# A change to a kernel

A Trainium2 kernel in raw Bass. Each change is traced through the code before it is run; then its result is given, and at the end why.

## The inputs

From the reference program:

~~~python
D_MODEL = 1024
BATCH = 1
SEQ = 512
DEPTH = 1
DEC_BATCH = 8
DEC_SEQ = 1
PAST_LEN = 4096
PAGE_SIZE = 128
D_MIX = D_MODEL
D_SSM = D_MIX // 2
D_GMLP = D_MIX - D_SSM
SSM_GROUP = 16
N_SSM_GROUPS = D_SSM // SSM_GROUP
SSM_STATE = 64
CHUNK = 128
N_GMLP_HEADS = 4
GMLP_HEAD = D_GMLP // N_GMLP_HEADS
N_EXPERT_GROUPS = 4
EXPERTS_PER_GROUP = 8
N_EXPERTS = N_EXPERT_GROUPS * EXPERTS_PER_GROUP
TOP_K_INNER = 2
D_EXPERT = D_MODEL // 2
D_IN = 2 * D_SSM + 2 * D_GMLP
EPS = 1e-6
DT_MIN = 1e-3
DT_MAX = 1e-1
kernel_name = 'hymba_s5_gmlp_hmoe_step'
~~~

The reference program's inputs, by name, type and shape:

~~~text
x_prompt: float32 [1, 512, 1024]
x_sample: float32 [8, 1, 1024]
state_ssm_re: float32 [1, 8, 32, 64]
state_ssm_im: float32 [1, 8, 32, 64]
norm1_g: float32 [1, 1024]
w_in: float32 [1, 1024, 2048]
lam_re: float32 [1, 32, 64]
lam_im: float32 [1, 32, 64]
log_dt: float32 [1, 32]
ssm_b_re: float32 [1, 32, 64, 16]
ssm_b_im: float32 [1, 32, 64, 16]
ssm_c_re: float32 [1, 32, 16, 64]
ssm_c_im: float32 [1, 32, 16, 64]
ssm_d: float32 [1, 32, 16]
gmlp_norm_g: float32 [1, 4, 128]
gmlp_w_s: float32 [1, 4, 128, 128]
gmlp_b_s: float32 [1, 4, 128]
out_norm_ssm_g: float32 [1, 512]
out_norm_gmlp_g: float32 [1, 512]
w_out: float32 [1, 1024, 1024]
norm2_g: float32 [1, 1024]
w_router_group: float32 [1, 1024, 4]
b_router_group: float32 [1, 4]
w_router_expert: float32 [1, 1024, 32]
b_router_expert: float32 [1, 32]
w_gate: float32 [1, 32, 1024, 512]
w_up: float32 [1, 32, 1024, 512]
w_down: float32 [1, 32, 512, 1024]
final_norm_g: float32 [1024]
~~~

## The kernel

This version passes the check below. Parts that the changes do not touch are left out, as marked.

~~~python
import itertools
import math
from contextlib import ExitStack
import concourse.bass as bass
from concourse import mybir
D = 1024
DS = 512
NP_, NS = 512, 8
NTOK = NP_ + NS
NT = 5
ROWS = [128, 128, 128, 128, NS]
KD = D // 128
NQ, NST = 16, 128
T = 4
NB = NP_ // T
UC = NB + 2 * NS
YC = NB + NS
HC = YC + 1
HALF = NTOK // 2
NH = 4
NG, EPG, NE = 4, 8, 32
DE = 512
# ... lines 23 to 31 left out
MAGIC = 12582912.0
# ... lines 33 to 36 left out
def build(nc, a, o):
# ... lines 38 to 40 left out
    with ctx:
        def sb(name, shape, dt=f32):
            return ctx.enter_context(nc.sbuf_tensor(name, shape, dt))
        def sem(name):
            return ctx.enter_context(nc.semaphore(name))
        hn2_d = nc.dram_tensor("hn2_d", (NTOK, D), f32, kind="Internal").ap()
        y2_d = nc.dram_tensor("y2_d", (2 * NTOK, D), f32, kind="Internal").ap()
        mem = sb("mem", [128, ARENA + 24928])
# ... lines 49 to 55 left out
        def at_word(at, *shape):
            n = math.prod(shape)
            v = mem[:, at:at + n]
            names = "abcde"[:len(shape)]
            if len(shape) == 1:
                return v
            return v.rearrange(f"p ({' '.join(names)}) -> p {' '.join(names)}",
                               **dict(zip(names, shape)))
        def view(at, *shape):
            return at_word(ARENA + at, *shape)
        QT = at_word(0, NQ, 2, 160)
        MT = at_word(5120, NQ, 128)
        U = at_word(7168, NQ, UC)
        H = at_word(9472, 2, NQ, HC)
        PTst = at_word(9472, NQ, 2, T, 32)
        T4 = at_word(13856, 2, 4, 512)
        prod1 = at_word(13856, NQ, T, 16)
        prod2 = at_word(15136, NQ, T, 16)
# ... lines 74 to 79 left out
        CT = at_word(17440, 2, NQ, 16)
        xTg = at_word(17952, KD, NTOK)
        PT = at_word(17952, NQ, 2, NST)
        uT = at_word(17952, 4, NTOK)
        vb = at_word(22112, 4, DS)
        sT = at_word(22112, 4, NTOK)
# ... lines 86 to 92 stand in the diff
        dec = at_word(46144, 4, NB)
        gmg = at_word(46656, DS)
        rrow = at_word(46656, NTOK)
        WT = at_word(47176, NH, 128)
        Lp = at_word(47688, 2, NQ, 5)
        hfin = at_word(47848, 2, NQ)
        idx = at_word(47880, NB)
        pk = at_word(48016, 344)
        bsb = at_word(48384, NH, 128)
        sc = at_word(48896, 16, NQ)
        hnew = at_word(49152, 2, NS, NQ)
        sigT = cut(0, 4, NTOK)
        vbs = cut(2080, DS)
        ones_m = cut(2592, 128)
        vsq = cut(0, 4, DS)
        vsq_s = [at_word(24192 + 128 * h, 128) for h in range(3)] + [cut(2720, 128)]
# ... lines 109 to 113 left out
        h0T = pk[:, 88:344].rearrange("p (r n q) -> p r n q", r=2, n=NS)
        vsT = sc[:, 8:10, :].rearrange("p a q -> p (a q)").rearrange("p (h n) -> p h n", h=NH)
        tsm = cut(0, 4, 512)[0:NS]
        hn2T = view(8808, KD, 128)
        hn2 = view(9832, 2, D)
        x2 = view(12288, NT, D)
# ... lines 120 to 131 left out
        epsc = tiny[:, 71:72]
        halfpi = tiny[:, 72:73]
        g2 = tiny[:, 84:92]
        st = sb("st", [128, 64])
# ... lines 136 to 144 left out
        wr = early(400, KD, 36)
# ... lines 146 to 184 left out
        psA = ctx.enter_context(nc.psum_tensor("psA", [128, 4, 512], f32))
        psB = ctx.enter_context(nc.psum_tensor("psB", [128, 4, 512], f32))
        in_k = [sem(f"in_k{k}") for k in range(KD // 2)]
        x_in = [sem(f"x_in{u}") for u in range(2)]
# ... lines 189 to 191 left out
        consts, ws_masked = sem("consts"), sem("ws_masked")
        dve_step, act_step, pool_step = sem("dve_step"), sem("act_step"), sem("pool_step")
        ms_rdy, xg_rdy, dt_rdy, ang_rdy, trig_rdy, rms_rdy, diag_rdy, rs_ps, hn_rdy = map(
            sem, "ms_rdy xg_rdy dt_rdy ang_rdy trig_rdy rms_rdy diag_rdy rs_ps hn_rdy".split())
        vb_ps, vbp_ps, vb_ev, z4_rdy, vbs_sum = map(
            sem, "vb_ps vbp_ps vb_ev z4_rdy vbs_sum".split())
        ptst_rdy, qt_rdy, turn_rdy, rot_rdy = map(sem, "ptst_rdy qt_rdy turn_rdy rot_rdy".split())
        xa_ps, ua_copied, ub_copied, pt_ps, pt_copied, m_ps, m_copied, v_ps, v_used = map(
            sem, "xa_ps ua_copied ub_copied pt_ps pt_copied m_ps m_copied v_ps v_used".split())
        ga_ps, sig_ev, gr, vbn, dec_rdy, dec_used, h_rdy, h0_rdy, hout_rdy = map(
            sem, "ga_ps sig_ev gr vbn dec_rdy dec_used h_rdy h0_rdy hout_rdy".split())
        s_ps, s_ev, ub_ps, u_ev, yb_rdy, sqb_rdy, sumb_ps, rtb_rdy, mixb_rdy = map(
            sem, "s_ps s_ev ub_ps u_ev yb_rdy sqb_rdy sumb_ps rtb_rdy mixb_rdy".split())
        y_ps, y_ev, ya_rdy, sqa_rdy, suma_ps, rta_rdy, mixa_rdy = map(
            sem, "y_ps y_ev ya_rdy sqa_rdy suma_ps rta_rdy mixa_rdy".split())
        o_ps, o_ev, o_sc = sem("o_ps"), sem("o_ev"), sem("o_sc")
        n2sq, n2rt, hn2_rdy, rest_in, x2T_ps, x2T_ev, lg_ps, lg_ev, wr_rdy, rt_rdy = map(
            sem, "n2sq n2rt hn2_rdy rest_in x2T_ps x2T_ev lg_ps lg_ev wr_rdy rt_rdy".split())
# ... lines 210 to 224 left out
        w_gu = a["w_gu"]
        w_dn = a["w_down"]
        ORDER = (0, 1, 2, 4, 3)
# ... lines 228 to 233 stand in the diff
            return ring[:, s, :].rearrange("p (k n) -> p k n", k=4)
        def by_pair(ps):
            return ps[:, :, :].rearrange("p a (b c) -> p (a b) c", c=256)
        def xsrc(t):
            return (a["x_prompt"][0, t * 128:(t + 1) * 128, :] if t < 4
                    else a["x_sample"].rearrange("b l d -> (b l) d"))
        def u_copy(ql, e, half):
            ps = (psA, psB)[half]
            src = ps[32 * ql:32 * ql + 32, :, 0:256].rearrange("p (m h) (b j) -> p j m h b", h=2, j=T)[:, 3 - e]
            dst = U[32 * e:32 * e + 32, :, NS:NS + NB].rearrange("p (x l) (h b) -> p l x h b", l=4, h=2)[:, ql, 2 * half:2 * half + 2]
            return dst, src
        U_SAMPLE = {3: 0, 0: NS + NB}
        def u_sample(ql, e, half):
            at, ps = U_SAMPLE[e], (psA, psB)[half]
            src = ps[32 * ql:32 * ql + 32, :, 256:256 + NS].rearrange("p (m h) n -> p h m n", h=2)[:, 1]
            dst = U[32 * e:32 * e + 32, :, at:at + NS].rearrange("p (x l) n -> p l x n", l=4)[:, ql, 2 * half:2 * half + 2]
            return dst, src
        own = {0: psA[:, 2:4, :], 1: psB[:, 0:2, :], 2: psB[:, 2:4, :], 3: psA[:, 2:4, :], 4: psA[:, 0:2, :]}
        def stored(eng, n, u):
            if not isinstance(n, int) or n > 0:
                eng.wait_ge(y_out[u], n * 16)
        @block.sync
        def _(sp):
# ... lines 257 to 266 stand in the diff
            sp.wait_ge(xa_ps, 4)
            unit(7, (ring[:, 7, :], a["w_ub"]))
            sp.wait_ge(ga_ps, 4)
            unit(6, (ring[:, 6, :], a["w_out"][1]))
            sp.wait_ge(vbn, NT)
            sp.dma_start(o[6].rearrange("o b l n -> (o b l) n"), vbs[0:NS]).then_inc(st_out, 16)
            sp.wait_ge(hout_rdy, 1)
            for r in range(2):
                sp.dma_start(o[2 + r], hfin[:, r]).then_inc(st_out, 16)
                sp.dma_start(o[4 + r], hnew[:, r]).then_inc(st_out, 16)
# ... lines 277 to 280 left out
            sp.wait_ge(s_ev, NH)
            sp.dma_start(g2, a["norm2_g"]).then_inc(rest_in, 16)
            sp.dma_start(brb[:, 0:NG], a["b_router_group"].to_broadcast([128, NG])).then_inc(rest_in, 16)
            sp.dma_start(brb[:, NG:], a["b_router_expert"].to_broadcast([128, NE])).then_inc(rest_in, 16)
            sp.wait_ge(mixb_rdy, 4)
            sp.dma_start(wr, a["w_router"]).then_inc(rest_in, 16)
# ... lines 287 to 292 stand in the diff
            load(2, 0)
            load(2, 1)
            sp.wait_ge(lg_ps, NT)
# ... lines 296 to 322 left out
            sp.dma_start(gfb, a["final_norm_g"].unsqueeze(0).to_broadcast([128, D])).then_inc(rest_in, 16)
            for u in range(2):
                sp.wait_ge(y_out[u], 16 * NE // 2)
            for t in LAST_ORDER:
                for c in range(2):
                    r0 = c * NTOK + t * 128
                    sp.dma_start(yin[0:ROWS[t], 2 * t + c, :], y2_d[r0:r0 + ROWS[t], :]).then_inc(y_in[t], 16)
            for n, t in enumerate(LAST_ORDER):
                sp.wait_ge(f_done, n + 1)
                dst = o[0][0, t * 128:(t + 1) * 128, :] if t < 4 else o[1].rearrange("b l d -> (b l) d")
                sp.dma_start(dst, x2[0:ROWS[t], t, :]).then_inc(f_out, 16)
            sp.wait_ge(f_out, 16 * NT)
        @block.scalar
        def _(act):
            A = nc.scalar.activation
            steps = [0]
            def link(ins):
                steps[0] += 1
                ins.then_inc(act_step, 1)
                act.wait_ge(act_step, steps[0])
            act.dma_start(pk, a["pack"]).then_inc(pk_in, 16)
            act.dma_start(Bb.rearrange("p r q h -> p (r q h)"), a["b_T"]).then_inc(b_in, 16)
            act.dma_start(CT.rearrange("p r q h -> p (r q h)"), a["c_T"]).then_inc(mid_in, 16)
            act.dma_start(WT.rearrange("p h i -> p (h i)"), a["ws_T"]).then_inc(mid_in, 16)
# ... lines 347 to 404 stand in the diff
            def decay(w):
                if w:
                    act.wait_ge(dec_used, w)
                A(dec[:, :, 1:NB], sc[:, 3, 4 * w:4 * w + 4].unsqueeze(2).to_broadcast([128, 4, NB - 1]), ACT.Copy).then_inc(dec_rdy, 1)
            act.wait_ge(consts, 2)
            decay(0)
            act.wait_ge(m_ps, 1)
            for r in range(2):
                ins = A(H[:, r, :, 0:NS], h0T[:, r].rearrange("p n q -> p q n"), ACT.Copy)
            ins.then_inc(h0_rdy, 1)
            for e in range(T):
                for j in range(4):
                    ins = A(MT[32 * e:32 * e + 32].rearrange("p (a j) n -> p j a n", j=4)[:, j, :, 32 * (3 - e):128],
                            psA[32 * j:32 * j + 32, 3, :].rearrange("p (a n) -> p a n", a=4)[:, :, 0:32 * (e + 1)], ACT.Copy)
# ... lines 419 to 424 left out
            for m in range(4):
# ... lines 426 to 428 left out
                A(uT[:, m, :].rearrange("p (a n) -> p a n", a=2), psA[:, 2 * (m % 2):2 * (m % 2) + 2, 0:HALF], ACT.Gelu).then_inc(u_ev, 1)
            for m in range(4):
                act.wait_ge(yb_rdy, m + 1)
                A(sT[:, m, :], uT[:, m, :], ACT.Square).then_inc(sqb_rdy, 1)
# ... lines 433 to 442 stand in the diff
            act.wait_ge(sumb_ps, 1)
            root_of_sums(rtb_rdy)
            for ql in range(1, 4):
                y_gelu(ql)
            for m in range(4):
                act.wait_ge(ya_rdy, m + 1)
                A(sigT[:, m, :], mixA[:, m, :], ACT.Square).then_inc(sqa_rdy, 1)
# ... lines 450 to 452 left out
            def square(n, t):
                r = ROWS[t]
# ... lines 455 to 457 left out
                A(hn2[0:r, n % 2, :], x2[0:r, t, :], ACT.Square, accum_out=ss[0:r, 0, t:t + 1]).then_inc(n2sq, 1)
                act.wait_ge(n2sq, n + 1)
                A(ss[0:r, 1, t:t + 1], ss[0:r, 0, t:t + 1], ACT.Sqrt, scale=1.0 / D, bias=epsc[0:r, :]).then_inc(n2rt, 1)
            def normed(n, t):
                r = ROWS[t]
                act.wait_ge(rt_rdy, n + 1)
                A(hn2[0:r, n % 2, :], x2[0:r, t, :], ACT.Copy, scale=ss[0:r, 3, t:t + 1]).then_inc(hn2_rdy, 1)
                act.wait_ge(hn2_rdy, n + 1)
                act.dma_start(hn2_d[t * 128:t * 128 + r, :], hn2[0:r, n % 2, :]).then_inc(hn2_out[n % 2], 16)
            def x2T_copy(n, t):
                act.wait_ge(x2T_ps, n + 1)
                r = ROWS[t]
# ... lines 470 to 476 stand in the diff
                    x2T_copy(n, n)
                normed(n, n)
            act.wait_ge(o_ps, 4)
            for g in range(4):
                ins = A(tsm[:, g, :], own[4][32 * g:32 * g + NS, 0, :], ACT.Copy)
# ... lines 482 to 491 left out
            A(fx[:, 0:1], epsc[:, :], ACT.Silu)
            act.wait_ge(xtbl_rdy, 1)
            def tile_step(s, i, u, last=False, before=True, own=False):
                ps, other = (psA, psB)[u], (psA, psB)[1 - u]
                act.wait_ge(gu_ps, s + 1)
                A(sg[64:128, u, :], ps[0:64, 1, :], ACT.Silu).then_inc(sg_rdy, 1)
# ... lines 498 to 501 left out
                with act.If(x0 < x1), act.Fori(x0, x1) as x:
# ... lines 503 to 505 left out
                    A(xhT, other[:, 2, 0:256].rearrange("p (k c) -> p k c", k=4), ACT.Copy).then_inc(xx_hTev, 1)
                    act.wait_ge(xx_dn, x + 1)
                    A(xyst[0:C, 0:512], other[0:64, 0, :], ACT.Copy).then_inc(xx_y0, 1)
                if own:
                    tail(s, i, u)
            def tail(s, n_stored, u):
                ps = (psA, psB)[u]
                act.wait_ge(hT_ps, s + 1)
                A(hT[:, u, :, :], ps[:, 2, 0:256].rearrange("p (k c) -> p k c", k=4), ACT.Copy).then_inc(hT_ev, 1)
                act.wait_ge(dn_ps, s + 1)
                stored(act, n_stored, u)
                A(yst[0:C, u, 0:512], ps[0:64, 3, :], ACT.Copy).then_inc(y0_ev, 1)
# ... lines 518 to 525 left out
            def scale_first(t):
                r = ROWS[t]
                act.wait_ge(y_in[t], 32)
                A(yin[0:r, 2 * t, :], yin[0:r, 2 * t, :], ACT.Copy, scale=cw[0:r, 0, t:t + 1]).then_inc(f_scaled, 1)
# ... lines 530 to 532 left out
            for n, t in enumerate(LAST_ORDER):
                if n + 2 < NT:
                    scale_first(LAST_ORDER[n + 2])
                r = ROWS[t]
                act.wait_ge(f_sum, n + 1)
                link(A(yin[0:r, 2 * t, :], x2[0:r, t, :], ACT.Square, accum_out=fx[0:r, t:t + 1]))
                A(ss[0:r, 2, t:t + 1], fx[0:r, t:t + 1], ACT.Sqrt, scale=1.0 / D, bias=epsc[0:r, :]).then_inc(f_rt, 1)
        @block.vector
        def _(dve):
            V = nc.vector
            steps = [0]
            def link(ins):
                steps[0] += 1
                ins.then_inc(dve_step, 1)
                dve.wait_ge(dve_step, steps[0])
            def tt(out, x, y, op):
                return V.tensor_tensor(out, x, y, op)
            def ts(out, x, s1, s2, op1, op2=None):
                return V.tensor_scalar(out, x, s1, s2, op1) if op2 is None else V.tensor_scalar(out, x, s1, s2, op1, op2)
            V.memset(epsc[:, :], EPS)
# ... lines 553 to 558 stand in the diff
            by5 = lambda v: v.unsqueeze(2).to_broadcast([128, NQ, 5])
            dve.wait_ge(pk_in, 16)
            dve.wait_ge(dt_rdy, 1)
            dve.wait_ge(consts, 1)
            tt(c[0], lr, dt, ALU.mult)
            link(tt(c[6], li, dt, ALU.mult))
            link(ts(c[7], c[6], 1.0 / TWO_PI, MAGIC, ALU.mult, ALU.add))
            link(ts(c[7], c[7], -MAGIC, None, ALU.add))
            for part in (PI2_A, PI2_B, PI2_C):
                link(V.scalar_tensor_tensor(c[6], c[7], -part, c[6], ALU.mult, ALU.add))
            link(ts(c[7], c[6], 1.0 / TWO_PI, None, ALU.mult))
            tt(pw[:, 0], by5(c[0]), e5, ALU.mult)
            link(tt(pw[:, 1], by5(c[7]), e5, ALU.mult))
            link(ts(pw[:, 2], pw[:, 1], MAGIC, None, ALU.add))
            link(ts(pw[:, 2], pw[:, 2], -MAGIC, None, ALU.add))
            link(tt(pw[:, 1], pw[:, 1], pw[:, 2], ALU.subtract))
            V.tensor_copy(c[10], pw[:, 1, :, 4]).then_inc(ang_rdy, 1)
# ... lines 576 to 585 left out
            def cmul(o_r, o_i, a_r, a_i, b_r, b_i, t1, t2):
                link(tt(t1, a_i, b_i, ALU.mult))
                link(tt(t2, a_r, b_r, ALU.mult))
                link(tt(o_r, t2, t1, ALU.subtract))
                link(tt(t1, a_r, b_i, ALU.mult))
                link(tt(t2, a_i, b_r, ALU.mult))
                link(tt(o_i, t1, t2, ALU.add))
            link(ts(c[13], P(0, 1), -1.0, None, ALU.add))
# ... lines 594 to 599 left out
            link(tt(c[8], c[8], c[9], ALU.subtract))
            link(tt(c[15], c[8], c[12], ALU.mult))
            dve.wait_ge(b_in, 16)
# ... lines 603 to 609 stand in the diff
                link(tt(prod1, Lb(0), Bx(r), ALU.mult))
                link(tt(prod2, Lb(1), Bx(1 - r), ALU.mult))
                for g in range(2):
                    h = slice(64 * g, 64 * g + 64)
                    ins = tt(PTst[h, :, r, :, 16 * g:16 * g + 16], prod1[h], prod2[h],
                             ALU.subtract if r == 0 else ALU.add)
                return ins
            link(input_map(0))
            dve.wait_ge(rms_rdy, 1)
            link(V.reciprocal(st[:, 16:21], st[:, 8:13]))
            tt(diag[0:NS, 4, 0:NS], ident[0:NS, 0:NS], st[0:NS, 20:21].to_broadcast([NS, NS]), ALU.mult)
# ... lines 621 to 646 stand in the diff
            def output_map(r):
                link(tt(prodq1, Lq(0), Cx(r), ALU.mult))
                link(tt(prodq2, Lq(1), Cx(1 - r), ALU.mult))
                for g in range(2):
                    h = slice(64 * g, 64 * g + 64)
# ... lines 652 to 657 stand in the diff
                for ql in range(2, 4):
                    V.tensor_copy(*u_copy(ql, e, 0))
# ... lines 660 to 667 stand in the diff
                r = ROWS[t]
                v = vb[:, t, :] if t < 4 else vbs[0:NS]
                for h in range(NH):
                    hs = slice(128 * h, 128 * h + 128)
# ... lines 672 to 677 stand in the diff
                    V.tensor_copy(*u_copy(ql, e, 1))
# ... lines 679 to 688 stand in the diff
                q4 = slice(4 * w, 4 * w + 4)
                B = [T4[:, w % 2, k].rearrange("p (q b) -> p q b", q=4) for k in range(4)]
                F = [T4[:, w % 2, k] for k in range(4)]
                sinb, cosb = rot[:, 0, q4], rot[:, 1, q4]
                Vr, Vi = (by_pair(psB)[:, 4 * r:4 * r + 4, 0:NB] for r in range(2))
# ... lines 694 to 698 left out
                if w == 3:
                    link(tt(vsT, by_pair(psB)[:, 7, YC:YC + 4 * NS].rearrange("p (h n) -> p h n", h=NH),
                            w00[:, :, 0:1].to_broadcast([128, NH, NS]), ALU.mult))
                    tt(vsT, vsT, w00[:, :, 1:2].to_broadcast([128, NH, NS]), ALU.add)
                for r in range(2):
                    hn = hnew[:, r, :, q4]
                    ins = tt(hn, hn, by_pair(psB)[:, 4 * r:4 * r + 4, NB:YC].rearrange("p q n -> p n q"), ALU.add)
# ... lines 706 to 715 left out
                tt(H[:, 0, q4, NS + 1:HC], B[0], B[2], ALU.subtract).then_inc(dve_step, 1)
# ... lines 717 to 723 left out
            for h in range(NH):
                dve.wait_ge(s_ps, NH)
                tt(sT[:, h, 0:NP_].rearrange("p (c i) -> p c i", c=4), psB[:, h, :].rearrange("p (c i) -> p c i", c=4),
                   bsb[:, h, :].unsqueeze(1).to_broadcast([128, 4, 128]), ALU.add).then_inc(s_ev, 1)
            link(V.tensor_copy(sT[:, :, NP_:NTOK], vsT))
            for m in range(4):
                dve.wait_ge(u_ev, m + 1)
                tt(uT[:, m, :], uT[:, m, :], sT[:, m, :], ALU.mult).then_inc(yb_rdy, 1)
            dve.wait_ge(rtb_rdy, 1)
            link(V.reciprocal(rrow, rrow))
# ... lines 734 to 740 stand in the diff
            link(V.reciprocal(rrow, rrow))
            for m in range(4):
                ins = V.scalar_tensor_tensor(mixA[:, m, :], mixA[:, m, :], gab[:, m:m + 1], rrow, ALU.mult, ALU.mult)
# ... lines 744 to 746 left out
            link(tt(wr, wr, g2.unsqueeze(2).to_broadcast([128, KD, 36]), ALU.mult))
# ... lines 748 to 770 left out
            def top_two(n, t):
# ... lines 772 to 784 left out
                mine, hit, count = (s32[0:r, k, :] for k in range(3))
# ... lines 786 to 794 left out
            def place(n, t):
# ... lines 796 to 807 left out
                tt(entry[0:r, t], oh12[0:r, t].unsqueeze(3).to_broadcast([r, 2, NE, 2]),
                   sv[0:r].unsqueeze(2).to_broadcast([r, 2, NE, 2]), ALU.mult).then_inc(slot_rdy, 1)
            for n, t in enumerate(ORDER):
                if t < 4:
                    dve.wait_ge(o_ps, n + 1)
                    dve.wait_ge(x_in[t // 3], X_ROWS[t // 3] * 16)
                    x2t = x2[:, t, :].rearrange("p (h n) -> p h n", h=2)
                    ins = tt(x2t, own[t], x2t, ALU.add)
                else:
                    dve.wait_ge(o_sc, 1)
                    dve.wait_ge(x_in[1], X_ROWS[1] * 16)
# ... lines 819 to 848 left out
            tt(ex[:, :, NG], m8[:, :, 1], m8[:, :, 0], ALU.subtract).then_inc(ex_in, 1)
# ... lines 850 to 867 left out
            tt(xentry, xoh.unsqueeze(3).to_broadcast([128, 2 * NT, NX + 1, 2]),
               vals.rearrange("p t j w -> p (t j) w").unsqueeze(2).to_broadcast([128, 2 * NT, NX + 1, 2]), ALU.mult).then_inc(xslot_rdy, 1)
            def xT_copy(s, u):
                dve.wait_ge(xgT_ps, s + 1)
                tt(xgT[:, u], (psA, psB)[u][:, 0, :].rearrange("p (k c) -> p k c", k=KD),
                   g2.unsqueeze(2).to_broadcast([128, KD, C]), ALU.mult).then_inc(xgT_ev, 1)
            def tail(s, n_stored, u):
                dve.wait_ge(dn_ps, s + 1)
                stored(dve, n_stored, u)
                V.tensor_copy(yst[0:C, u, 512:1024], (psA, psB)[u][64:128, 3, :]).then_inc(y1_ev, 1)
            def tile_step(s, i, u, last=False, before=True, own=False):
                ps, other = (psA, psB)[u], (psA, psB)[1 - u]
                dve.wait_ge(sg_rdy, s + 1)
                V.tensor_tensor(hh[0:64, u, :], sg[64:128, u, :], ps[64:128, 1, :], ALU.mult).then_inc(h_done, 1)
# ... lines 882 to 887 left out
                with dve.If(x0 < x1), dve.Fori(x0, x1) as x:
                    dve.wait_ge(xx_T, x + 1)
                    tt(xxgT, ps[:, 0, :].rearrange("p (k c) -> p k c", k=KD),
                       g2.unsqueeze(2).to_broadcast([128, KD, C]), ALU.mult).then_inc(xx_Tev, 1)
# ... lines 892 to 925 left out
            for n, t in enumerate(LAST_ORDER):
# ... lines 927 to 931 left out
                V.scalar_tensor_tensor(x2[0:r, t, :], x2[0:r, t, :], ss[0:r, 3, t:t + 1], gfb[0:r],
                                       ALU.mult, ALU.mult).then_inc(f_done, 1)
        @block.gpsimd
        def _(pool):
            G = nc.gpsimd
            steps = [0]
            def link(ins):
                steps[0] += 1
                ins.then_inc(pool_step, 1)
                pool.wait_ge(pool_step, steps[0])
            def tt(out, x, y, op):
                return G.tensor_tensor(out, x, y, op)
            link(G.memset(ident[:, :], 0.0))
            link(G.affine_select(out=ident[:, :], in_=ident[:, :], compare_op=ALU.not_equal, fill=1.0, base=0,
                                 pattern=[[-1, 128]], channel_multiplier=1))
# ... lines 947 to 955 stand in the diff
            G.affine_select(out=WT, in_=WT, compare_op=ALU.is_ge, fill=0.0, base=0,
                            pattern=[[0, NH], [1, 128]], channel_multiplier=-1).then_inc(ws_masked, 1)
            link(G.memset(trib[:, :], 1.0))
            G.memset(oneb[:, :], 1.0)
            G.affine_select(out=trib[:, :], in_=trib[:, :], compare_op=ALU.is_gt, fill=0.0, base=0,
                            pattern=[[1, 128]], channel_multiplier=-1)
            G.iota(iot, [[1, C]], base=0, channel_multiplier=0, allow_small_or_imprecise_dtypes=True).then_inc(iota_rdy, 1)
            pool.wait_ge(m_ps, 1)
            G.memset(H[:, :, :, NS:NS + 1], 0.0).then_inc(h0_rdy, 1)
            pool.wait_ge(st_out, 16 * 5)
            pool.wait_ge(s_ev, NH)
            for j in range(2):
                ins = G.iota(rowid[:, :, j], [[128, NT]], base=j * NTOK + 1, channel_multiplier=1,
# ... lines 969 to 980 left out
            def wait_before(signal, count):
                count = count if isinstance(count, int) else pool.to_reg(count)
                pool.wait_ge(tbl_rdy, 1)
                pool.wait_ge(signal, count)
            def fetch_first(s):
                gather(xg[0:C, s, :], tbl[:, s, 0:1]).then_inc(xg_in[s], 16)
            def fetch(s, u):
                G.tensor_copy(ig[:, u:u + 1], tbl[:, bass.ds(s, 1), 0]).then_inc(ig_rdy, 1)
                wait_before(ig_rdy, s - 1)
                gather(xg[0:C, u, :], ig[:, u:u + 1]).then_inc(xg_in[u], 16)
            def store(s, n_stored, u):
                stored(pool, n_stored, u)
                G.tensor_copy(isc[:, u:u + 1], tbl[:, bass.ds(s, 1), 1]).then_inc(is_rdy, 1)
# ... lines 994 to 997 left out
            def fetch_further(x):
                G.tensor_copy(igx[:, :], tblx[:, bass.ds(x, 1), :].rearrange("c t w -> c (t w)")).then_inc(xx_ig, 1)
# ... lines 1000 to 1038 left out
            for n, t in enumerate(LAST_ORDER):
                r = ROWS[t]
                pool.wait_ge(f_scaled, n + 1)
                tt(x2[0:r, t, :], x2[0:r, t, :], yin[0:r, 2 * t, :], ALU.add).then_inc(f_first, 1)
        @block.tensor
        def _(pe):
            def mm(out, lhsT, rhs, start, stop):
                return nc.tensor.matmul(out, lhsT, rhs, start=start, stop=stop, skip_group_check=True)
            def tr(out, in_):
                p = in_.shape[0]
                b0 = in_.base_partition() if callable(in_.base_partition) else in_.base_partition
                return nc.tensor.transpose(out, in_, ident[b0:b0 + p, b0:b0 + p])
# ... lines 1051 to 1056 stand in the diff
                        ins.then_inc(vb_ps, 1)
            for k in range(KD):
# ... lines 1059 to 1069 stand in the diff
                        pe.wait_ge(first, k + 2)
                    for j, (lo, hi) in enumerate(halves):
                        ins = mm(ps[:, b + j, 0:hi - lo], w[:, k, 128 * m:128 * m + 128], hnT[:, k, lo:hi], k == 0, k == KD - 1)
                return ins
            BLOCKS, EVEN = ((0, 256), (256, NTOK)), ((0, HALF), (HALF, NTOK))
            pe.wait_ge(w_full[7], 16)
            for m in range(4):
                if m < 2:
                    pe.wait_ge(vb_ev, 2 * m + 2)
                if m == 2:
                    pe.wait_ge(hn_rdy, KD + 1)
                if m == 3:
                    pe.wait_ge(z4_rdy, 1)
                to_T((psA, psB)[m // 2], 2 * (m % 2), as8(7), m, BLOCKS, hn_rdy if m == 0 else None).then_inc(xa_ps, 1)
            pe.wait_ge(ptst_rdy, 1)
            pe.wait_ge(ua_copied, 2)
# ... lines 1086 to 1092 left out
            pe.wait_ge(qt_rdy, 1)
# ... lines 1094 to 1117 left out
            for m in range(4):
# ... lines 1119 to 1123 left out
                to_T(psA, 2 * (m % 2), as8(6), m, EVEN).then_inc(ga_ps, 1)
# ... lines 1125 to 1131 left out
            for m in range(4):
# ... lines 1133 to 1136 left out
                to_T(psA, 2 * (m % 2), as8(7), m, EVEN).then_inc(ub_ps, 1)
            def y_wave(ql):
                if ql == 0:
                    pe.wait_ge(s_ev, NH)
                    pe.wait_ge(h_rdy, 4)
                    pe.wait_ge(h0_rdy, 2)
                if ql >= 2:
                    pe.wait_ge(y_ev, ql - 1)
                for m in range(4):
                    q = 4 * m + ql
                    out = by_pair(psB)[:, 4 * (ql % 2) + m, 0:YC]
                    mm(out, MT[:, q, :], U[:, q, 0:YC], True, False)
                    mm(out, QT[:, q, 0, 32:160], H[:, 0, q, 0:YC], False, False)
                    ins = mm(out, QT[:, q, 1, 32:160], H[:, 1, q, 0:YC], False, True)
                ins.then_inc(y_ps, 1)
            def sums(sq, ready, done):
                for k in range(4):
                    pe.wait_ge(ready, k + 1)
                    for j in range(2):
                        ins = mm(psA[:, j, 0:HALF], ones_m, sq[:, k, HALF * j:HALF * j + HALF], k == 0, k == 3)
                ins.then_inc(done, 1)
            y_wave(0)
            pe.wait_ge(u_ev, 4)
            sums(sT, sqb_rdy, sumb_ps)
            for ql in range(1, 4):
# ... lines 1162 to 1186 stand in the diff
                    mm(psB[:, 1, 0:128], ident[:, :], ident[:, :], True, True)
            def count_before(n, t):
                r = ROWS[t]
                out = psA[0:r, 1, 32 * n:32 * n + NE]
                pe.wait_ge(oh_rdy, n + 1)
                for m in range(n):
                    b = ORDER[m]
                    mm(out, oneb[0:ROWS[b], 0:r], ohb[0:ROWS[b], b, :], m == 0, False)
                mm(out, trib[0:r, 0:r], ohb[0:r, t, :], n == 0, True).then_inc(pre_ps, 1)
            pe.wait_ge(w_full[6], 32)
            out_half(0, 1)
            pe.wait_ge(y_ev, 3)
            out_half(1, 1)
            sums(sigT, sqa_rdy, suma_ps)
            pe.wait_ge(y_ev, 4)
            out_half(2, 1)
# ... lines 1203 to 1229 stand in the diff
            for n in range(NT):
                r = ROWS[n]
                ins = mm(psB[:, 2, 0:NE], oneb[0:r, :], ohb[0:r, n, :], n == 0, n == NT - 1)
# ... lines 1233 to 1235 left out
            for n, (t, j) in enumerate(itertools.product(range(NT), range(2))):
                r = ROWS[t]
                ins = mm(psA[0:C, 3, 0:2 * NE], row_oh[0:r, t, j, :], entry[0:r, t, j].rearrange("p e w -> p (e w)"), n == 0, n == 2 * NT - 1)
            ins.then_inc(tbl_ps, 1)
            pe.wait_ge(tbl_rdy, 1)
            def further_table():
                pe.wait_ge(xslot_rdy, 1)
                for n, (t, j) in enumerate(itertools.product(range(NT), range(2))):
                    r = ROWS[t]
                    ins = mm(psA[0:C, 3, 128:128 + 2 * (NX + 1)], row_oh[0:r, t, j, :], xentry[0:r, 2 * t + j].rearrange("p x w -> p (x w)"),
                             n == 0, n == 2 * NT - 1)
                ins.then_inc(xtbl_ps, 1)
            def x_T(out, x):
# ... lines 1249 to 1271 left out
            def wait_before(signal, count):
                count = count if isinstance(count, int) else pe.to_reg(count)
                pe.wait_ge(slot_rdy, 1)
                pe.wait_ge(signal, count)
            def tile_step(i, j, last=False, before=True, own=False, split=False):
                s, u, g = i * 6 + j, j % 2, j % 3
                ps, other = (psA, psB)[u], (psA, psB)[1 - u]
# ... lines 1279 to 1285 left out
                gate_up(ps[:, 1, :], xgT[:, u], g, n, (lambda: half_used(x0 >= x1)) if split else None).then_inc(gu_ps, 1)
# ... lines 1287 to 1289 left out
                if not last:
                    wait_before(xg_in[1 - u], (i * 3 + ((j + 1) // 2 + 1)) * 16)
                    x_T(other[:, 0, :], xg[0:C, 1 - u, :]).then_inc(xgT_ps, 1)
# ... lines 1293 to 1300 left out
                with pe.If(x0 < x1), pe.Fori(x0, x1) as x:
                    wait_before(xx_in, (x + 1) * 16)
                    x_T(ps[:, 0, :], xxg[0:C]).then_inc(xx_T, 1)
# ... lines 1304 to 1315 left out
                if own:
                    wait_before(h_done, s + 1)
                    h_T(ps[:, 2, :], hh[0:64, u, :]).then_inc(hT_ps, 1)
                    pe.wait_ge(hT_ev, s + 1)
                    down(ps[:, 3, :], hT[:, u], g, n).then_inc(dn_ps, 1)
# ... lines 1321 to 1326 left out
            x_T(psA[:, 0, :], xg[0:C, 0, :]).then_inc(xgT_ps, 1)
# ... lines 1328 to 1337 left out
            h_T(psB[:, 2, :], hh[0:64, 1, :]).then_inc(hT_ps, 1)
            pe.wait_ge(hT_ev, NE)
            down(psB[:, 3, :], hT[:, 1], (NE - 1) % 3, (NE - 1) // 3).then_inc(dn_ps, 1)
# ... lines 1341 to 1343 left out
def kernel(**inputs):
# ... lines 1345 to 1352 left out
    halves = [by_row(given[n][0], KD).reshape(NE, 2, 4, 128, DE) for n in ("w_gate", "w_up")]
# ... lines 1354 to 1391 left out
~~~

## The check

Each version is built for the chip and then run in the instruction-level simulator with its race detector on. The run must end, and the outputs must be finite and agree with the reference within bounds. A version can fail by a data race, a semaphore race, a deadlock, NaN or inf, wrong values, a read of memory that it has not written, or a refusal by the build. The simulator fills memory that was never written with NaN and refuses most reads of bytes that still belong to an earlier tile.

## Change 1, to the kernel above

~~~diff
--- before.py
+++ after.py
@@ -86,7 +86,9 @@
         rot = at_word(32768, 2, NQ, NB)
         junk = [at_word(41984 + D * t if t < 4 else 32768, D) for t in range(NT)]
         diag = at_word(33792, NT, 128)
-        z4 = at_word(34432, 4, DS)[0:NS]
+        z4 = at_word(13856, 4, DS)[0:NS]
+        yg = at_word(13856, 4, 4, YC)
+        hn2T_s = at_word(36456, KD, NS)
         hnT = at_word(41984, KD, NTOK)
         mixA = at_word(41984, 4, NTOK)
         mixB = at_word(44064, 4, NTOK)
@@ -228,6 +230,7 @@
         LAST_ORDER = (4, 0, 1, 2, 3)
         PRIOR = [0] * 6 + [2, 3, 0]
         X_ROWS = [3, 2]
+        IN_GROUP = [0, 1, 2, 2, 3, 3, 3, 3]
         def as8(s):
             return ring[:, s, :].rearrange("p (k n) -> p k n", k=KD)
         def as4(s):
@@ -257,10 +260,11 @@
             def unit(s, src):
                 sp.dma_start(src[0], src[1]).then_inc(w_full[s], 16)
             for k in range(KD):
-                sp.dma_start(xTg[:, k, :], a["x_T"][k]).then_inc(in_k[k // 2], 16)
-                sp.dma_start(as8(6)[:, k, :], a["w_vb"][k]).then_inc(in_k[k // 2], 16)
-            for t in range(NT):
-                sp.dma_start(x2[0:ROWS[t], t, :], xsrc(t)).then_inc(x_in[t // 3], 16)
+                sp.dma_start(xTg[:, k, :], a["x_T"][k]).then_inc(in_k[IN_GROUP[k]], 16)
+                sp.dma_start(as8(6)[:, k, :], a["w_vb"][k]).then_inc(in_k[IN_GROUP[k]], 16)
+                if k == 3:
+                    for t in range(NT):
+                        sp.dma_start(x2[0:ROWS[t], t, :], xsrc(t)).then_inc(x_in[t // 3], 16)
             unit(7, (ring[:, 7, :], a["w_xa"]))
             sp.wait_ge(vbp_ps, 1)
             unit(6, (ring[:, 6, :], a["w_ga"]))
@@ -287,6 +291,7 @@
             sp.wait_ge(y_ps, 4)
             for j in range(3):
                 load(0, j)
+            sp.wait_ge(ya_rdy, 1)
             for j in range(3):
                 load(1, j)
             sp.wait_ge(o_ps, NT)
@@ -347,58 +352,62 @@
             act.dma_start(gmg, a["gmlp_norm_g"].rearrange("o h d -> o (h d)").to_broadcast([128, DS])).then_inc(mid_in, 16)
             act.dma_start(bsb.rearrange("p h i -> p (h i)"), a["gmlp_b_s"].rearrange("o h i -> o (h i)").to_broadcast([128, DS])).then_inc(mid_in, 16)
             def scale_x(k):
-                act.wait_ge(in_k[k // 2], 64)
+                act.wait_ge(in_k[IN_GROUP[k]], 32 * IN_GROUP.count(IN_GROUP[k]))
                 A(xTg[:, k, :], xTg[:, k, :], ACT.Copy, scale=g1[:, k:k + 1]).then_inc(xg_rdy, 1)
             act.wait_ge(pk_in, 16)
             A(sc[:, 2, :], lT[:, 2, :], ACT.Exp).then_inc(dt_rdy, 1)
-            for k in range(4):
-                scale_x(k)
+            scale_x(0)
+            scale_x(1)
             act.wait_ge(ang_rdy, 1)
             act.wait_ge(ms_rdy, 1)
             A(pw[:, 0], pw[:, 0], ACT.Exp)
             A(sc[:, 3, :], sc[:, 0, :], ACT.Exp, scale=4.0)
-            scale_x(4)
-            scale_x(5)
             A(pw[:, 3], pw[:, 1], ACT.Sin, scale=TWO_PI_IN)
             A(pw[:, 4], pw[:, 1], ACT.Sin, scale=PI_IN).then_inc(trig_rdy, 1)
-            scale_x(6)
-            scale_x(7)
+            scale_x(2)
+            scale_x(3)
             for t in range(NT):
                 act.wait_ge(x_in[t // 3], X_ROWS[t // 3] * 16)
                 ins = A(junk[t][0:ROWS[t]], x2[0:ROWS[t], t, :], ACT.Square, accum_out=st[0:ROWS[t], t:t + 1])
             link(ins)
             A(st[:, 8:13], st[:, 0:5], ACT.Sqrt, scale=1.0 / D, bias=epsc[:, :]).then_inc(rms_rdy, 1)
+            for k in range(4, KD):
+                scale_x(k)
             act.wait_ge(diag_rdy, 1)
             for t in range(4):
                 act.wait_ge(vb_ps, t + 1)
                 A(vb[:, t, :], psA[:, t, :], ACT.Gelu, scale=st[:, 16 + t:17 + t]).then_inc(vb_ev, 1)
             act.wait_ge(vbp_ps, 1)
+            act.wait_ge(ptst_rdy, 1)
             for j in range(4):
                 ins = A(z4[:, j, :], psB[32 * j:32 * j + NS, 2, :], ACT.Copy)
             ins.then_inc(z4_rdy, 1)
+            def squares(t):
+                v = vb[:, t, :] if t < 4 else vbs[0:NS]
+                for h in range(NH):
+                    A(vsq[:, t, 128 * h:128 * h + 128] if t < 4 else vsq_s[h][0:NS], v[:, 128 * h:128 * h + 128], ACT.Square,
+                      accum_out=st[0:ROWS[t], 24 + 4 * t + h:25 + 4 * t + h])
+            act.wait_ge(vb_ev, 4)
+            for t in range(4):
+                squares(t)
+            act.wait_ge(vbs_sum, 1)
+            link(A(vbs[0:NS], vbs[0:NS], ACT.Gelu, scale=st[0:NS, 20:21]))
+            squares(4)
+            link(A(st[0:1, 63:64], st[0:1, 63:64], ACT.Copy))
+            A(st[:, 24:44], st[:, 24:44], ACT.Sqrt, scale=1.0 / 128, bias=epsc[:, :]).then_inc(gr, 1)
+            act.wait_ge(xa_ps, 2)
+            act.wait_ge(consts, 3)
+            for e in range(T):
+                for ql in range(2):
+                    ins = A(*u_copy(ql, e, 0), ACT.Copy)
+                    if e in U_SAMPLE:
+                        ins = A(*u_sample(ql, e, 0), ACT.Copy)
+            ins.then_inc(ua_copied, 1)
             act.wait_ge(turn_rdy, 1)
             r0, r1 = (rot[:, r].rearrange("p q b -> p (q b)") for r in range(2))
             link(A(r1, r0, ACT.Abs))
             A(r0, r0, ACT.Sin, scale=TWO_PI_IN)
             A(r1, r1, ACT.Sin, scale=-TWO_PI_IN, bias=halfpi[:, :]).then_inc(rot_rdy, 1)
-            act.wait_ge(vbs_sum, 1)
-            link(A(vbs[0:NS], vbs[0:NS], ACT.Gelu, scale=st[0:NS, 20:21]))
-            for t in range(NT):
-                v = vb[:, t, :] if t < 4 else vbs[0:NS]
-                for h in range(NH):
-                    A(vsq[:, t, 128 * h:128 * h + 128] if t < 4 else vsq_s[h][0:NS], v[:, 128 * h:128 * h + 128], ACT.Square,
-                      accum_out=st[0:ROWS[t], 24 + 4 * t + h:25 + 4 * t + h])
-                if t == 1:
-                    act.wait_ge(xa_ps, 2)
-                    act.wait_ge(consts, 3)
-                    for e in range(T):
-                        for ql in range(2):
-                            ins = A(*u_copy(ql, e, 0), ACT.Copy)
-                            if e in U_SAMPLE:
-                                ins = A(*u_sample(ql, e, 0), ACT.Copy)
-                    ins.then_inc(ua_copied, 1)
-            link(A(st[0:1, 63:64], st[0:1, 63:64], ACT.Copy))
-            A(st[:, 24:44], st[:, 24:44], ACT.Sqrt, scale=1.0 / 128, bias=epsc[:, :]).then_inc(gr, 1)
             for g in range(8):
                 act.wait_ge(pt_ps, g + 1)
                 A(PT[:, 2 * g:2 * g + 2, :, :].rearrange("p q r s -> p (q r s)"), psA[:, g % 3, :], ACT.Copy).then_inc(pt_copied, 1)
@@ -433,10 +442,7 @@
             def y_gelu(ql):
                 act.wait_ge(y_ps, ql + 1)
                 bank = 2 * (ql % 2)
-                for i in range(T):
-                    dst = mixA[32 * ql:32 * ql + 32, :, 0:NP_].rearrange("p m (b i) -> p i m b", i=T)[:, i]
-                    A(dst, by_pair(psB)[32 * i:32 * i + 32, 2 * bank:2 * bank + 4, NS:NS + NB], ACT.Gelu)
-                A(mixA[32 * ql:32 * ql + 32, :, NP_:NTOK], by_pair(psB)[0:32, 2 * bank:2 * bank + 4, 0:NS], ACT.Gelu).then_inc(y_ev, 1)
+                A(yg[:, ql], by_pair(psB)[:, 2 * bank:2 * bank + 4, 0:YC], ACT.Gelu).then_inc(y_ev, 1)
             def root_of_sums(ready):
                 A(rrow.rearrange("p (a n) -> p a n", a=2), psA[:, 0:2, 0:HALF], ACT.Sqrt, scale=1.0 / DS, bias=epsc[:, :]).then_inc(ready, 1)
             y_gelu(0)
@@ -470,7 +476,7 @@
                 if t < 4:
                     A(hn2T[:, :, 0:r], own[t].rearrange("p a (b n) -> p (a b) n", n=128), ACT.Copy).then_inc(x2T_ev, 1)
                 else:
-                    A(hn2T[:, :, 0:r], own[t][:, 0, 0:KD * NS].rearrange("p (k n) -> p k n", k=KD), ACT.Copy).then_inc(x2T_ev, 1)
+                    A(hn2T_s, own[t][:, 0, 0:KD * NS].rearrange("p (k n) -> p k n", k=KD), ACT.Copy).then_inc(x2T_ev, 1)
             for n in range(3):
                 square(n, n)
                 if n < 2:
@@ -553,6 +559,7 @@
             V.memset(halfpi[:, :], math.pi / 2)
             link(V.memset(st[:, :], 1.0))
             V.memset(ss[:, :, :], 1.0).then_inc(ms_rdy, 1)
+            V.memset(PTst, 0.0)
             lr, li, dt = lT[:, 0, :], lT[:, 1, :], sc[:, 2, :]
             c = [sc[:, j, :] for j in range(16)]
             e5 = idx[:, 0:5].unsqueeze(1).to_broadcast([128, NQ, 5])
@@ -603,7 +610,6 @@
             k_r = c[14].unsqueeze(2).to_broadcast([128, NQ, 16])
             k_i = c[15].unsqueeze(2).to_broadcast([128, NQ, 16])
             cmul(Bc[:, 0], Bc[:, 1], k_r, k_i, Bb[:, 0], Bb[:, 1], prod1[:, :, 0, :], prod1[:, :, 1, :])
-            dve.wait_ge(consts, 2)
             Lb = lambda r: Lp[:, r, :, 0:T].unsqueeze(3).to_broadcast([128, NQ, T, 16])
             Bx = lambda r: Bc[:, r].unsqueeze(2).to_broadcast([128, NQ, T, 16])
             def input_map(r):
@@ -621,26 +627,28 @@
             tt(diag[:, 0:4, :], ident[:, :].unsqueeze(1).to_broadcast([128, 4, 128]),
                st[:, 16:20].unsqueeze(2).to_broadcast([128, 4, 128]), ALU.mult).then_inc(diag_rdy, 1)
             input_map(1).then_inc(ptst_rdy, 1)
+            dve.wait_ge(xg_rdy, KD)
             dve.wait_ge(rs_ps, 1)
             tt(hnT[:, :, NP_:NTOK], xTg[:, :, NP_:NTOK], psB[:, 1, 0:NS].unsqueeze(1).to_broadcast([128, KD, NS]),
                ALU.mult).then_inc(hn_rdy, 1)
             for k in range(KD):
                 tt(hnT[:, k, 0:NP_], xTg[:, k, 0:NP_], psB[:, 0, :], ALU.mult).then_inc(hn_rdy, 1)
+            b4 = c[10].unsqueeze(2).to_broadcast([128, NQ, NB])
+            bx = idx.unsqueeze(1).to_broadcast([128, NQ, NB])
+            link(tt(rot[:, 0], b4, bx, ALU.mult))
+            link(ts(rot[:, 1], rot[:, 0], MAGIC, None, ALU.add))
+            link(ts(rot[:, 1], rot[:, 1], -MAGIC, None, ALU.add))
+            tt(rot[:, 0], rot[:, 0], rot[:, 1], ALU.subtract).then_inc(turn_rdy, 1)
             dve.wait_ge(z4_rdy, 1)
             link(tt(z4[:, 0], z4[:, 0], z4[:, 1], ALU.add))
             link(tt(z4[:, 2], z4[:, 2], z4[:, 3], ALU.add))
             tt(vbs[0:NS], z4[:, 0], z4[:, 2], ALU.add).then_inc(vbs_sum, 1)
-            b4 = c[10].unsqueeze(2).to_broadcast([128, NQ, NB])
-            bx = idx.unsqueeze(1).to_broadcast([128, NQ, NB])
             dve.wait_ge(vbs_sum, 1)
-            link(tt(rot[:, 0], b4, bx, ALU.mult))
-            link(ts(rot[:, 1], rot[:, 0], MAGIC, None, ALU.add))
-            link(ts(rot[:, 1], rot[:, 1], -MAGIC, None, ALU.add))
-            tt(rot[:, 0], rot[:, 0], rot[:, 1], ALU.subtract).then_inc(turn_rdy, 1)
             dve.wait_ge(ptst_rdy, 1)
             tt(Dd[0:32], ident[0:32, 0:32].unsqueeze(1).to_broadcast([32, NQ, 32]),
                Dc.unsqueeze(2).to_broadcast([32, NQ, 32]), ALU.mult)
             dve.wait_ge(mid_in, 64)
+            dve.wait_ge(consts, 2)
             QTe = QT.rearrange("p q r (e n) -> p q r e n", e=5)
             Lq = lambda r: Lp[:, r].unsqueeze(3).to_broadcast([128, NQ, 5, 16])
             Cx = lambda r: CT[:, r].unsqueeze(2).to_broadcast([128, NQ, 5, 16])
@@ -652,6 +660,9 @@
                     ins = tt(QTe[h, :, r, :, 16 * g:16 * g + 16], prodq1[h], prodq2[h], ALU.subtract)
                 return ins
             link(output_map(0))
+            link(ts(CT[:, 1], CT[:, 1], -1.0, None, ALU.mult))
+            output_map(1).then_inc(qt_rdy, 1)
+            dve.wait_ge(qt_rdy, 1)
             dve.wait_ge(consts, 3)
             dve.wait_ge(xa_ps, 2)
             for e in range(T):
@@ -660,8 +671,6 @@
                     if e in U_SAMPLE:
                         ins = V.tensor_copy(*u_sample(ql, e, 0))
             ins.then_inc(ua_copied, 1)
-            link(ts(CT[:, 1], CT[:, 1], -1.0, None, ALU.mult))
-            output_map(1).then_inc(qt_rdy, 1)
             dve.wait_ge(gr, 1)
             link(V.reciprocal(st[:, 44:64], st[:, 24:44]))
             for t in range(NT):
@@ -672,6 +681,10 @@
                     ins = V.scalar_tensor_tensor(v[:, hs], v[:, hs], st[0:r, 44 + 4 * t + h:45 + 4 * t + h], gmg[0:r, hs],
                                                  ALU.mult, ALU.mult)
                 ins.then_inc(vbn, 1)
+            L1 = lambda r: Lp[:, r, :, 1].unsqueeze(1).to_broadcast([128, NS, NQ])
+            hs1 = T4[:, 0, 0, 0:128].rearrange("p (n q) -> p n q", n=NS)
+            hs2 = T4[:, 0, 1, 0:128].rearrange("p (n q) -> p n q", n=NS)
+            cmul(hnew[:, 0], hnew[:, 1], L1(0), L1(1), h0T[:, 0], h0T[:, 1], hs1, hs2)
             dve.wait_ge(xa_ps, 4)
             for e in range(T):
                 for ql in range(4):
@@ -679,10 +692,6 @@
                     if e in U_SAMPLE:
                         ins = V.tensor_copy(*u_sample(ql, e, 1))
             ins.then_inc(ub_copied, 1)
-            L1 = lambda r: Lp[:, r, :, 1].unsqueeze(1).to_broadcast([128, NS, NQ])
-            hs1 = T4[:, 0, 0, 0:128].rearrange("p (n q) -> p n q", n=NS)
-            hs2 = T4[:, 0, 1, 0:128].rearrange("p (n q) -> p n q", n=NS)
-            cmul(hnew[:, 0], hnew[:, 1], L1(0), L1(1), h0T[:, 0], h0T[:, 1], hs1, hs2)
             dve.wait_ge(rot_rdy, 1)
             dve.wait_ge(m_ps, 1)
             for w in range(4):
@@ -734,7 +743,13 @@
             dve.wait_ge(ub_ps, 4)
             for m in range(4):
                 V.scalar_tensor_tensor(mixB[:, m, :], uT[:, m, :], gab[:, 4 + m:5 + m], rrow, ALU.mult, ALU.mult).then_inc(mixb_rdy, 1)
-            dve.wait_ge(y_ev, 4)
+            for ql in range(4):
+                dve.wait_ge(y_ev, ql + 1)
+                for i in range(T):
+                    V.tensor_copy(mixA[32 * ql:32 * ql + 32, :, 0:NP_].rearrange("p m (b i) -> p i m b", i=T)[:, i],
+                                  yg[32 * i:32 * i + 32, ql, :, NS:YC])
+                ins = V.tensor_copy(mixA[32 * ql:32 * ql + 32, :, NP_:NTOK], yg[0:32, ql, :, 0:NS])
+            link(ins)
             for m in range(4):
                 tt(mixA[:, m, :], mixA[:, m, :], sigT[:, m, :], ALU.mult).then_inc(ya_rdy, 1)
             dve.wait_ge(rta_rdy, 1)
@@ -947,9 +962,9 @@
             G.iota(idx, [[1, NB]], base=0, channel_multiplier=0, allow_small_or_imprecise_dtypes=True).then_inc(consts, 1)
             G.memset(ones_m, 1.0)
             G.memset(dec, 0.0)
-            link(G.memset(PTst, 0.0))
-            link(G.memset(QT, 0.0))
-            G.memset(MT, 0.0).then_inc(consts, 1)
+            G.memset(QT, 0.0).then_inc(consts, 1)
+            pool.wait_ge(ang_rdy, 1)
+            G.memset(MT, 0.0)
             G.memset(U[:, :, 0:NS], 0.0)
             G.memset(U[:, :, NS + NB:UC], 0.0).then_inc(consts, 1)
             pool.wait_ge(mid_in, 64)
@@ -1051,6 +1066,12 @@
             pe.wait_ge(consts, 1)
             for k in range(KD):
                 pe.wait_ge(xg_rdy, k + 1)
+                if k == 6:
+                    pe.wait_ge(consts, 2)
+                    pe.wait_ge(diag_rdy, 1)
+                    for t in range(4):
+                        mm(psB[:, 0, 128 * t:128 * t + 128], ones_m, diag[:, t, :], True, True)
+                    mm(psB[:, 1, 0:NS], ones_m[0:NS], diag[0:NS, 4, 0:NS], True, True).then_inc(rs_ps, 1)
                 for t in range(4):
                     ins = mm(psA[:, t, :], xTg[:, k, 128 * t:128 * t + 128], as8(6)[:, k, :], k == 0, k == KD - 1)
                     if k == KD - 1:
@@ -1059,11 +1080,6 @@
                 j = k % 4
                 ins = mm(psB[32 * j:32 * j + NS, 2, :], xTg[:, k, NP_:NTOK], as8(6)[:, k, :], k < 4, k >= 4)
             ins.then_inc(vbp_ps, 1)
-            pe.wait_ge(consts, 2)
-            pe.wait_ge(diag_rdy, 1)
-            for t in range(4):
-                mm(psB[:, 0, 128 * t:128 * t + 128], ones_m, diag[:, t, :], True, True)
-            mm(psB[:, 1, 0:NS], ones_m[0:NS], diag[0:NS, 4, 0:NS], True, True).then_inc(rs_ps, 1)
             def to_T(ps, b, w, m, halves, first=None):
                 for k in range(KD):
                     if first:
@@ -1162,25 +1178,26 @@
                 y_wave(ql)
             wo = [as4(7), as4(6)]
             mix = [mixA, mixB]
-            def out_half(t, j):
-                for h in range(2):
+            def out_half(t, j, halves=(0, 1)):
+                for h in halves:
                     for k in range(4):
                         if t == 0:
                             pe.wait_ge(mixb_rdy if j else mixa_rdy, k + 1)
                         ins = mm(own[t][:, h, :], mix[j][:, k, 128 * t:128 * t + 128],
                                  wo[j][:, k, 512 * h:512 * h + 512], j == 1 and k == 0, j == 0 and k == 3)
                 return ins
-            def router(n, t):
-                r = ROWS[t]
-                ps = own[t]
+            def turn(n, t):
+                r = ROWS[t]
                 pe.wait_ge(o_ev, n + 1)
                 for k in range(KD):
-                    ins = tr(ps[:, k // 4, 128 * (k % 4):128 * (k % 4) + r] if t < 4 else ps[:, 0, NS * k:NS * k + NS],
+                    ins = tr(own[t][:, k // 4, 128 * (k % 4):128 * (k % 4) + r] if t < 4 else own[t][:, 0, NS * k:NS * k + NS],
                              x2[0:r, t, 128 * k:128 * k + 128])
                 ins.then_inc(x2T_ps, 1)
+            def logits(n, t):
+                r = ROWS[t]
                 pe.wait_ge(x2T_ev, n + 1)
                 for k in range(KD):
-                    ins = mm(ps[0:r, 0, 64 * n:64 * n + 36], hn2T[:, k, 0:r], wr[:, k, :], k == 0, k == KD - 1)
+                    ins = mm(own[t][0:r, 0, 64 * n:64 * n + 36], hn2T[:, k, 0:r] if t < 4 else hn2T_s[:, k, :], wr[:, k, :], k == 0, k == KD - 1)
                 ins.then_inc(lg_ps, 1)
             def keep_busy(n):
                 for k in range(n):
@@ -1203,27 +1220,34 @@
             pe.wait_ge(w_full[7], 48)
             out_half(0, 0).then_inc(o_ps, 1)
             out_half(1, 0).then_inc(o_ps, 1)
+            turn(0, 0)
+            out_half(2, 0, (0,))
             pe.wait_ge(wr_rdy, 1)
-            router(0, 0)
-            out_half(2, 0).then_inc(o_ps, 1)
-            router(1, 1)
+            logits(0, 0)
+            out_half(2, 0, (1,)).then_inc(o_ps, 1)
+            turn(1, 1)
             for k in range(4):
                 for j in range(2):
                     for h in range(2):
                         g = 2 * j + h
                         ins = mm(own[4][32 * g:32 * g + NS, 0, :], mix[j][:, k, NP_:NTOK], wo[j][:, k, 512 * h:512 * h + 512], k == 0, k == 3)
             ins.then_inc(o_ps, 1)
+            logits(1, 1)
             pe.wait_ge(lg_ev, 1)
             out_half(3, 1)
-            router(2, 2)
+            turn(2, 2)
+            out_half(3, 0, (0,))
+            logits(2, 2)
+            turn(3, 4)
             count_before(0, 0)
             count_before(1, 1)
-            router(3, 4)
-            out_half(3, 0).then_inc(o_ps, 1)
+            out_half(3, 0, (1,)).then_inc(o_ps, 1)
+            logits(3, 4)
             pe.wait_ge(slot_rdy, 2)
             count_before(2, 2)
             count_before(3, 4)
-            router(4, 3)
+            turn(4, 3)
+            logits(4, 3)
             keep_busy(6)
             pe.wait_ge(slot_rdy, 4)
             count_before(4, 3)
~~~

### Trace

1. The hunks in order:
   - z4 moves to 13856; yg is new at 13856; hn2T_s is new at 36456.
   - IN_GROUP regroups the `in_k` counts, and the x2 loads start after k=3.
   - `load(1, j)` waits on ya_rdy.
   - ACT: scale_x order, z4 wait, `squares`, u copies and rot order; y_gelu writes yg; the sample x2T copy goes to hn2T_s.
   - DVE: PTst memset, moved `consts` wait, xg_rdy wait, rot earlier, output_map(1) before the u copies, cmul earlier, mixA built from yg.
   - Pool: PTst memset gone, QT signals consts 2, MT waits on ang_rdy.
   - PE: rs_ps products at k=6, router split into turn and logits, out_half split by half.

2. Input groups. IN_GROUP.count gives 1, 1, 2, 4, with two DMAs of 16 per k, so the totals are 32, 32, 64, 128. The wait `32 * IN_GROUP.count(...)` asks for exactly those full totals. k=0 waits for 32, k=3 for 64, k=7 for 128. Four semaphores exist (KD//2). PE reads the weights only after xg_rdy, which ACT raises after that wait. x_in still totals 48 and 32. Closed.

3. Pool memsets. consts 1 is iota, consts 2 is the QT memset, consts 3 is the last U memset. ones_m and dec come before QT on the same cores and partitions, so QT's completion covers them. MT falls under consts 3, and ACT waits `consts, 3` before its u copies and later MT copies. Does `ang_rdy` close a cycle? DVE reaches ang_rdy with pk_in, dt_rdy and consts 1, all earlier. No cycle. DVE writes QT only after the moved `consts, 2` wait.

4. PTst. The DVE memset covers 9472..13568 and precedes many linked DVE operations before input_map writes there. Each link waits for a later DVE completion, so the partial writes land on zeros. PE reads it after ptst_rdy.

5. Early PE. At k=6 PE has xg_rdy 7, then waits for consts 2 and diag_rdy. ACT raises rms_rdy before scale_x(4..7). DVE's diag_rdy needs rms_rdy, trig_rdy and b_in, none from PE. The products go to psB banks 0 and 1, while the vb groups sit in psA, so no open accumulation is cleared. The sample groups in psB bank 2 come later. DVE's hnT now reads all xTg slices, closed by `dve.wait_ge(xg_rdy, KD)`.

6. z4 at 13856..15904 on partitions 0..7. Does it meet prod1 (13856..14880) or prod2 (15136..16160)? ACT waits ptst_rdy, raised by the last input_map reader. DVE reads z4 and waits vbs_sum before output_map and later T4 work. H ends at 9472 + 4384 = 13856, exactly below. PE overwrites psB banks 2 and 3 only at m=3 after z4_rdy. Safe.

7. rot at 32768..36864 overlaps junk[4] and diag (33792..34432). DVE has passed rms_rdy, which covers the junk writes, and rs_ps, which covers PE's diag reads. The old z4 overlap is gone. ACT touches rot after turn_rdy. Ordered.

8. The squares. `act.wait_ge(vb_ev, 4)` covers the Gelu writes of vb; the vbs Gelu is linked before squares(4). The linked st[63] copy precedes the Sqrt of st[24:44]. The new order leaves gr with fewer predecessors. ACT copies ql 0 and 1 (partitions 0..63 of psA), DVE ql 2 and 3 (64..127). The Trainium skill's PSUM page says different quadrants of one bank may be accessed together.

9. DVE middle. output_map(0) is linked, CT[:,1] is negated under a link, output_map(1) signals qt_rdy and DVE waits on it. The cmul scratch hs1 (13856..13984) and hs2 (14368..14496) follows that wait. Its inputs Lp and h0T are ready. PE needs ua_copied 2 for PT, and neither copier waits on PT. No cycle.

10. yg is 16 × 136 = 2176 words, 13856..16032, over T4. The scan's last T4 readers are DVE work before s_ev. y_wave(0) waits `s_ev, NH`, and y_gelu(0) waits y_ps 1, so the scan has finished with T4. Shapes: yg[:, ql] is [128,4,136], and the source pair rows 0:4 or 4:8 with 0:136 match. NS:YC is 128 columns, as before. For ql=0, i=3: yg[96:128] goes to mixA[0:32], a one-input copy between quadrants. The sample copy keeps yg[0:32, ql, :, 0:8]. For ql=3 the wait is y_ev 4. The last copy is linked before the multiply by sigT. mixA over hnT: y_ps follows the ub matmuls in PE order, so hnT is no longer read.

11. Could an expert load overwrite yg? `load(1, j)` now waits for ya_rdy 1, raised after the linked copies. load(0) comes before that wait; load's body is left out, but the added wait fits buffer 1 being the one over yg.

12. Router data. hn2T_s is 64 words, 36456..36520. If ARENA is 24576, as fits the two 12288-word buffers below it, hn2 ends at 36456 exactly and x2 begins at 36864. SP waits `lg_ps, NT` before going on to the loads after (2,1), so the last reader is done. Order: turn0, logits0, turn1, logits1, turn2, logits2, turn3, logits3, turn4, logits4. An ACT copy waits x2T_ps n+1, which PE raises after logits(n-1), so hn2T is never overwritten under a reader.

13. Router banks. logits(0) writes psA bank 2 after x2T_ev 1. out_half(2,·) stays in psB 2 and 3 until o_ps 3. out_half(3,1) waits lg_ev 1. Between the halves of out_half(3,0), PE touches psB bank 2 and psA banks 0 and 1; psA bank 3's written bits stay set. turn3 needs o_ev 4, hence o_sc after ACT's read of bank 0. o_ps is raised as t = 0, 1, 2, 4, 3, matching ORDER.

14. Could the new waits block? logits(1) needs x2T_ev 2; ACT's copy follows normed(0), which needs rt_rdy 1, not o_ps 4. turn3 now precedes count_before(0). A cycle would need DVE to wait for pre_ps before the add for n=3. The placement of `place` is in left-out lines, so this stays open. No printed line makes that cycle.

15. Weighing. Every new alias has a printed order: ptst_rdy for z4, s_ev through y_ps for yg, ya_rdy for the load, PE order plus x2T_ps for hn2T. The riskiest new access is yg over T4, closed by `pe.wait_ge(s_ev, NH)` and the y_ps wait. The residual risk is the unseen place order against turn3. The forecast is a pass.

Verdict before the run: it passes the check (chance of passing: 82 in 100).

### Result

The version passed the check.

## Why change 1 passed

A near version failed with a data race:

~~~text
RaceCondition: Single-core race (core 0)
WRITE(mem) without proper synchronization with prior op READ(mem) which is DVE instruction #224, but this WRITE is only synchronized with DVE instructions through #223. The current op is SDMA packets on HWDGE queue of SP (qSPDynamicHW) engines 0,1,2,3,4,5,6,7,8,9,10,11,12,13,14,15 (#38 on engine 0).
Prior Instruction I-1172 : DVE TensorCopy wait:S[y_ev]>=1 out=[dt.float32@mem_set+41984:[[49504, 32], [520, 4], [4, 128]]] in=[dt.float32@mem_set+13864:[[49504, 32], [136, 4], [1, 128]]] 
[cut]
~~~

From that version to this one:

~~~diff
--- before.py
+++ after.py
@@ -290,7 +290,7 @@
             sp.dma_start(wr, a["w_router"]).then_inc(rest_in, 16)
             sp.wait_ge(y_ps, 4)
-            sp.wait_ge(y_ev, 4)
             for j in range(3):
                 load(0, j)
+            sp.wait_ge(ya_rdy, 1)
             for j in range(3):
                 load(1, j)
~~~

The riskiest new access is the DVE read of `yg` at 13856..16032. Before the change, `y_gelu` wrote `mixA` straight from PSUM. Now ACT writes `yg`, and DVE copies it to `mixA` later. An expert load whose destination covers those words must therefore wait for DVE.

The near version had `sp.wait_ge(y_ev, 4)` before the loads. ACT raises `y_ev` without having waited for DVE's copies out of `yg`, so that count says nothing about them. The message names a DVE TensorCopy waiting on y_ev>=1 that reads from 13864 (13856 + `NS`) and writes 41984. It is the ql=0, i=0 copy, DVE #224. The SP transfer was synchronized only through #223.

The passing version puts `sp.wait_ge(ya_rdy, 1)` before `load(1, j)`. DVE raises `ya_rdy` on the first `mixA` multiply, which follows `link(ins)` on the last copy, so the `yg` reads are over. `load(0, j)` stays ahead of that wait and the run is clean, so the racing transfer was likely a `load(1, j)`; the body of `load` is left out and the message does not name it.

The deciding rule comes from the message and code: a DMA that overwrites SBUF which another engine's compute instruction reads needs a wait tied to that last reader, and the semaphore of the buffer's writer, raised without a wait for that reader, does not supply it. The earlier aliasing of `yg` with `T4` is closed by `pe.wait_ge(s_ev, NH)`.

The trace in hindsight. Steps 10 and 11 decided it: `yg` over the scan's `T4`, and the load held back by `ya_rdy`. Step 11 inferred the destination from the added wait because `load` is left out; the near version's race supports it. Step 12 assumed an `ARENA` of 24576. The message's row step of 49504, less the 24928 in `mem`, gives exactly that, so `hn2T_s` at 36456..36520 does lie in the gap before `x2` at 36864. Step 14 left open whether `place` could block `turn(3, 4)`; the clean run shows no deadlock. Steps 5 and 13 also leaned on left-out DVE and ACT lines. The simulator's pass does not settle chip behaviour.

To carry over. When a new staging buffer adds a later read of some SBUF words, check that any DMA reusing those words waits on a semaphore raised after the new reader, not on the one raised by the buffer's writer.
